# Blocks of at most 64 rows in the expert loop: fp32 matmuls on unsplit weights, with column halves stacked over the partitions

A Trainium2 kernel in Tile, reviewed for correctness before it was run.

## The reference

~~~python
import jax, jax.numpy as jnp
from jax import lax
import numpy as np
D_MODEL = 1024
BATCH = 1
SEQ = 1024
DEPTH = 1
CHUNK = 64
D_MIX = D_MODEL
D_MLSTM = D_MIX // 2
N_MLSTM_HEADS = 4
DH_MLSTM = D_MLSTM // N_MLSTM_HEADS
CONV_W = 4
D_GMLP = D_MIX - D_MLSTM
N_GMLP_GROUPS = 8
DG_GMLP = D_GMLP // N_GMLP_GROUPS
GMLP_BLOCK = 128
D_IN = 4 * D_MLSTM + 2 * N_MLSTM_HEADS + 2 * D_GMLP
N_EXPERT_GROUPS = 4
EXPERTS_PER_GROUP = 8
N_EXPERTS = N_EXPERT_GROUPS * EXPERTS_PER_GROUP
TOP_K = 2
D_FF_EXPERT = 512
MOE_BLOCK = 128
EPS = 1e-6
kernel_name = "hymba_mlstm_gmlp_hiermoe"
def rms_norm(x, g):
    xf = x.astype(jnp.float32)
    y = xf * lax.rsqrt(jnp.mean(xf * xf, axis=-1, keepdims=True) + EPS)
    return (y * g.astype(jnp.float32)).astype(x.dtype)
def head_rms(x):
    xf = x.astype(jnp.float32)
    return xf * lax.rsqrt(jnp.mean(xf * xf, axis=-1, keepdims=True) + EPS)
def causal_depthwise_conv(x, w):
    k = w.shape[0]
    s = x.shape[1]
    xp = jnp.pad(x, ((0, 0), (k - 1, 0), (0, 0)))
    y = w[0] * xp[:, 0:s]
    for i in range(1, k):
        y = y + w[i] * xp[:, i:i + s]
    return y
def mlstm_chunkwise(q, k, v, i_pre, f_pre):
    b_, s_, h_, dh = q.shape
    nc = s_ // CHUNK
    def to_chunks(a):
        a = a.reshape((b_, nc, CHUNK, h_) + a.shape[3:])
        return jnp.moveaxis(a, (1, 3), (0, 2))
    log_f = jax.nn.log_sigmoid(f_pre)
    xs = (to_chunks(q), to_chunks(k), to_chunks(v), to_chunks(i_pre), to_chunks(log_f))
    causal = jnp.tril(jnp.ones((CHUNK, CHUNK), dtype=bool))
    def step(carry, inp):
        c_st, n_st, m_st = carry
        qc, kc, vc, ic, lfc = inp
        bcum = jnp.cumsum(lfc, axis=-1)
        d = jnp.where(causal, bcum[..., :, None] - bcum[..., None, :] + ic[..., None, :], -jnp.inf)
        inter = bcum + m_st[..., None]
        m_t = jnp.maximum(inter, jnp.max(d, axis=-1))
        s = jnp.einsum('bhld,bhsd->bhls', qc, kc) * jnp.exp(d - m_t[..., None])
        w_inter = jnp.exp(inter - m_t)
        numer = jnp.einsum('bhls,bhsd->bhld', s, vc) + w_inter[..., None] * jnp.einsum('bhvd,bhld->bhlv', c_st, qc)
        nq = jnp.sum(s, axis=-1) + w_inter * jnp.einsum('bhd,bhld->bhl', n_st, qc)
        h = numer / jnp.maximum(jnp.abs(nq), jnp.exp(-m_t))[..., None]
        b_last = bcum[..., -1]
        w_state = b_last[..., None] - bcum + ic
        m_new = jnp.maximum(b_last + m_st, jnp.max(w_state, axis=-1))
        decay = jnp.exp(b_last + m_st - m_new)
        ws = jnp.exp(w_state - m_new[..., None])
        c_new = decay[..., None, None] * c_st + jnp.einsum('bhl,bhlv,bhld->bhvd', ws, vc, kc)
        n_new = decay[..., None] * n_st + jnp.einsum('bhl,bhld->bhd', ws, kc)
        return (c_new, n_new, m_new), h
    init = (jnp.zeros((b_, h_, dh, dh), jnp.float32), jnp.zeros((b_, h_, dh), jnp.float32),
            jnp.zeros((b_, h_), jnp.float32))
    _, hs = lax.scan(step, init, xs)
    return jnp.moveaxis(hs, (0, 2), (1, 3)).reshape(b_, s_, h_, dh)
def hybrid_mixer(xn, w_in, conv_qk, b_igate, b_fgate, g_mlstm_out, g_gmlp_v, w_spatial, b_spatial, g_gmlp_out, w_out):
    b_, s_, _ = xn.shape
    hh = N_MLSTM_HEADS
    proj = jnp.einsum('bsd,de->bse', xn, w_in)
    cuts = [2 * D_MLSTM, 3 * D_MLSTM, 4 * D_MLSTM, 4 * D_MLSTM + 2 * hh, 4 * D_MLSTM + 2 * hh + D_GMLP]
    qk, v_m, o_pre, if_pre, u_g, v_g = jnp.split(proj, cuts, axis=-1)
    qk = jax.nn.silu(causal_depthwise_conv(qk, conv_qk))
    q, k = jnp.split(qk.astype(jnp.float32), 2, axis=-1)
    q = q.reshape(b_, s_, hh, DH_MLSTM)
    k = k.reshape(b_, s_, hh, DH_MLSTM) * (DH_MLSTM ** -0.5)
    vm = v_m.astype(jnp.float32).reshape(b_, s_, hh, DH_MLSTM)
    i_pre = if_pre[..., :hh].astype(jnp.float32) + b_igate.astype(jnp.float32)
    f_pre = if_pre[..., hh:].astype(jnp.float32) + b_fgate.astype(jnp.float32)
    h_m = mlstm_chunkwise(q, k, vm, i_pre, f_pre)
    h_m = jax.nn.sigmoid(o_pre.astype(jnp.float32)).reshape(b_, s_, hh, DH_MLSTM) * h_m
    y_m = (head_rms(h_m).reshape(b_, s_, D_MLSTM) * g_mlstm_out.astype(jnp.float32)).astype(xn.dtype)
    nb = s_ // GMLP_BLOCK
    u = jax.nn.gelu(u_g)
    vg = rms_norm(jax.nn.gelu(v_g), g_gmlp_v)
    vb = vg.reshape(b_, nb, GMLP_BLOCK, N_GMLP_GROUPS, DG_GMLP)
    tri = jnp.tril(jnp.ones((GMLP_BLOCK, GMLP_BLOCK), dtype=w_spatial.dtype))
    mix = jnp.einsum('gts,bnsgc->bntgc', w_spatial * tri, vb) + b_spatial.T[:, :, None]
    gated = u.reshape(b_, nb, GMLP_BLOCK, N_GMLP_GROUPS, DG_GMLP) * mix
    y_g = (head_rms(gated).reshape(b_, s_, D_GMLP) * g_gmlp_out.astype(jnp.float32)).astype(xn.dtype)
    y = jnp.concatenate([y_m, y_g], axis=-1)
    return jnp.einsum('bse,ed->bsd', y, w_out)
def hierarchical_moe(xn, w_rg, b_rg, w_re, b_re, w_gate, w_up, w_down):
    b_, s_, d = xn.shape
    t = b_ * s_
    xf = xn.reshape(t, d)
    p_g = jax.nn.softmax((xf @ w_rg).astype(jnp.float32) + b_rg.astype(jnp.float32), axis=-1)
    g_sel = jnp.argmax(p_g, axis=-1)
    p_gsel = jnp.take_along_axis(p_g, g_sel[:, None], axis=-1)[:, 0]
    le = ((xf @ w_re).astype(jnp.float32) + b_re.astype(jnp.float32)).reshape(t, N_EXPERT_GROUPS, EXPERTS_PER_GROUP)
    le = jnp.take_along_axis(le, g_sel[:, None, None], axis=1)[:, 0]
    top_p, top_i = lax.top_k(jax.nn.softmax(le, axis=-1), TOP_K)
    top_p = top_p / jnp.sum(top_p, axis=-1, keepdims=True)
    weights = p_gsel[:, None] * top_p
    experts = (g_sel[:, None] * EXPERTS_PER_GROUP + top_i).astype(jnp.int32)
    n_pairs = t * TOP_K
    e_flat = experts.reshape(-1)
    tok_flat = jnp.repeat(jnp.arange(t, dtype=jnp.int32), TOP_K)
    w_flat = weights.reshape(-1)
    order = jnp.argsort(e_flat)
    e_sorted = e_flat[order]
    counts = jnp.zeros((N_EXPERTS,), jnp.int32).at[e_flat].add(1)
    padded = (counts + MOE_BLOCK - 1) // MOE_BLOCK * MOE_BLOCK
    starts = jnp.cumsum(counts) - counts
    pad_ends = jnp.cumsum(padded)
    pad_starts = pad_ends - padded
    dest = pad_starts[e_sorted] + jnp.arange(n_pairs, dtype=jnp.int32) - starts[e_sorted]
    n_blocks = n_pairs // MOE_BLOCK + N_EXPERTS
    n_rows = n_blocks * MOE_BLOCK
    row_tok = jnp.full((n_rows,), t, jnp.int32).at[dest].set(tok_flat[order])
    row_w = jnp.zeros((n_rows,), jnp.float32).at[dest].set(w_flat[order])
    block_e = jnp.minimum(jnp.searchsorted(pad_ends, jnp.arange(n_blocks, dtype=jnp.int32) * MOE_BLOCK, side='right'),
                          N_EXPERTS - 1)
    x_pad = jnp.concatenate([xf, jnp.zeros((1, d), xf.dtype)], axis=0)
    xb = x_pad[row_tok].reshape(n_blocks, MOE_BLOCK, d)
    def expert_block(args):
        xblk, e = args
        hid = jax.nn.silu(xblk @ w_gate[e]) * (xblk @ w_up[e])
        return hid @ w_down[e]
    yb = lax.map(expert_block, (xb, block_e)).reshape(n_rows, d)
    y = jax.ops.segment_sum(yb * row_w[:, None].astype(yb.dtype), row_tok, num_segments=t + 1)[:t]
    return y.reshape(b_, s_, d)
def setup_inputs(seed: int = 0) -> dict:
    key = jax.random.key(seed)
    ks = jax.random.split(key, 20)
    f32 = jnp.float32
    nrm = lambda k, shape, scale: jax.random.normal(k, shape, f32) * scale
    return {
        "x": nrm(ks[0], (BATCH, SEQ, D_MODEL), 1.0),
        "norm1_g": 1.0 + nrm(ks[1], (DEPTH, D_MODEL), 0.02),
        "w_in": nrm(ks[2], (DEPTH, D_MODEL, D_IN), D_MODEL ** -0.5),
        "conv_qk": nrm(ks[3], (DEPTH, CONV_W, 2 * D_MLSTM), CONV_W ** -0.5),
        "b_igate": nrm(ks[4], (DEPTH, N_MLSTM_HEADS), 0.1),
        "b_fgate": jnp.linspace(3.0, 6.0, N_MLSTM_HEADS, dtype=f32)[None, :] + nrm(ks[5], (DEPTH, N_MLSTM_HEADS), 0.1),
        "g_mlstm_out": 1.0 + nrm(ks[6], (DEPTH, D_MLSTM), 0.02),
        "g_gmlp_v": 1.0 + nrm(ks[7], (DEPTH, D_GMLP), 0.02),
        "w_spatial": nrm(ks[8], (DEPTH, N_GMLP_GROUPS, GMLP_BLOCK, GMLP_BLOCK), 0.5 * GMLP_BLOCK ** -0.5),
        "b_spatial": 1.0 + nrm(ks[9], (DEPTH, N_GMLP_GROUPS, GMLP_BLOCK), 0.01),
        "g_gmlp_out": 1.0 + nrm(ks[10], (DEPTH, D_GMLP), 0.02),
        "w_out": nrm(ks[11], (DEPTH, D_MIX, D_MODEL), D_MIX ** -0.5),
        "norm2_g": 1.0 + nrm(ks[12], (DEPTH, D_MODEL), 0.02),
        "w_router_group": nrm(ks[13], (DEPTH, D_MODEL, N_EXPERT_GROUPS), D_MODEL ** -0.5),
        "b_router_group": nrm(ks[14], (DEPTH, N_EXPERT_GROUPS), 0.01),
        "w_router_expert": nrm(ks[15], (DEPTH, D_MODEL, N_EXPERTS), D_MODEL ** -0.5),
        "b_router_expert": nrm(ks[16], (DEPTH, N_EXPERTS), 0.01),
        "w_gate": nrm(ks[17], (DEPTH, N_EXPERTS, D_MODEL, D_FF_EXPERT), D_MODEL ** -0.5),
        "w_up": nrm(ks[18], (DEPTH, N_EXPERTS, D_MODEL, D_FF_EXPERT), D_MODEL ** -0.5),
        "w_down": nrm(ks[19], (DEPTH, N_EXPERTS, D_FF_EXPERT, D_MODEL), D_FF_EXPERT ** -0.5),
        "final_g": 1.0 + nrm(jax.random.fold_in(key, 99), (D_MODEL,), 0.02),
    }
def reference(x, norm1_g, w_in, conv_qk, b_igate, b_fgate, g_mlstm_out, g_gmlp_v, w_spatial, b_spatial,
              g_gmlp_out, w_out, norm2_g, w_router_group, b_router_group, w_router_expert, b_router_expert,
              w_gate, w_up, w_down, final_g):
    h = x
    for l in range(DEPTH):
        h = h + hybrid_mixer(rms_norm(h, norm1_g[l]), w_in[l], conv_qk[l], b_igate[l], b_fgate[l],
                             g_mlstm_out[l], g_gmlp_v[l], w_spatial[l], b_spatial[l], g_gmlp_out[l], w_out[l])
        h = h + hierarchical_moe(rms_norm(h, norm2_g[l]), w_router_group[l], b_router_group[l],
                                 w_router_expert[l], b_router_expert[l], w_gate[l], w_up[l], w_down[l])
    return rms_norm(h, final_g)
_drawn_inputs = setup_inputs
def setup_inputs(seed=0):
    import zlib
    import numpy as np
    out = dict(_drawn_inputs(seed))
    spreads = {}
    factors = {'b_igate': 64.0,
     'g_mlstm_out': 10.359,
     'g_gmlp_v': 51.568,
     'b_spatial': 64.0,
     'g_gmlp_out': 10.788,
     'b_router_group': 24.626,
     'b_router_expert': 21.091,
     'final_g': 8.064,
     'norm2_g': 5.913}
    for name, (base, spread) in spreads.items():
        noise = np.random.default_rng([zlib.crc32(name.encode()), seed]).standard_normal(out[name].shape)
        drawn = base * np.exp(spread * noise) if base else spread * noise
        out[name] = __import__('jax').numpy.asarray(drawn.astype(out[name].dtype))
    for name, factor in factors.items():
        out[name] = (out[name] * factor).astype(out[name].dtype)
    return out
~~~

## The kernel before

This version passed the check below.

Parts that the change does not touch are left out, as marked.

~~~python
import math
from contextlib import ExitStack
import concourse.bass as bass
import concourse.tile as tile
from concourse import mybir
from concourse.bass import ds
from concourse._compat import with_exitstack
from concourse.masks import make_identity
F32 = mybir.dt.float32
F32R = mybir.dt.float32r
BF16 = mybir.dt.bfloat16
I32 = mybir.dt.int32
U32 = mybir.dt.uint32
AF = mybir.ActivationFunctionType
OP = mybir.AluOpType
AX = mybir.AxisListType
P = 128
T = 1024
D = 1024
KT = D // P
HALF = 512
NHALF = T // HALF
TT = HALF // P
NH = 4
NG = 8
DG = 64
QK0, TM0 = 0, 1024
GW = [412, 412, 412, 410, 410]
G0 = [0, 412, 824, 1236, 1646]
SEG = [("v", 0, 512), ("o", 512, 1024), ("g", 1024, 1032), ("u", 1032, 1544), ("w", 1544, 2056)]
EPS = 1e-6
NE = 32
FF = 512
NEG = -1e30
NEGP = -3e38
NSTAT = 3
NHOT = 2
CAPS = [128, 128, 128, 256, 256] + [128] * 3 + [112] + [104] + [96] * 2 + [88] + [80] * 5 + [64] * 5 + [56] + \
       [48] * 4 + [40] * 3 + [64]
SPL = 4
FG = NE - 2
YS = (5, 7, 9)
E_ = mybir.EngineType
TMS = (E_.DVE, E_.Activation)
MS = (E_.PE, E_.DVE, E_.Activation, E_.Pool)
NXE = 3
RE, RL, RT = 14, 9, 3
XO = 5
XP = 5
SEQ = [
# ... lines 51 to 53 left out
HOOK = [[0, 4, 10, 14], [0, 2, 0, 11]]
TAGS = [n + str(c) for c in (2, 3, 0, 1) for n in "rl"]
HOTS = [10, 16]
PF = [0, 4, 4, 5]
PD = 3
ENGS = (mybir.EngineType.SP, mybir.EngineType.Pool)
KO = [4, 5, 6, 7, 0, 1, 2, 3]
MAXX = 48
CO = [2, 3, 0, 1]
POSR = T + P
SENT = 1 << 20
@with_exitstack
def trunk_kernel(ctx: ExitStack, tc: tile.TileContext, x, norm1_g, w_in, conv_qk, b_igate, b_fgate,
# ... lines 67 to 74 left out
    const = ctx.enter_context(tc.tile_pool(name="const", bufs=1))
    ring = ctx.enter_context(tc.tile_pool(name="ring", bufs=4))
    spl = ctx.enter_context(tc.tile_pool(name="spl", bufs=SPL))
    psum = ctx.enter_context(tc.tile_pool(name="psum", bufs=1, space=bass.MemoryType.PSUM))
    dram = ctx.enter_context(tc.tile_pool(name="dram", bufs=1, space=bass.MemoryType.DRAM))
    rt = ctx.enter_context(tc.tile_pool(name="rt", bufs=1))
    small = ctx.enter_context(tc.tile_pool(name="small", bufs=2))
    def acc():
        return psum.tile([P, 512], F32, name="acc", bufs=5)
    def sm():
        return psum.tile([P, 512], F32, name="sm", bufs=3)
    def chunk(src, n):
        raw = ring.tile([P, 1024], F32, name="raw")
        if len(src.shape) == 3:
            a, b = src.shape[1], src.shape[2]
            nc.sync.dma_start(raw[:, :n].rearrange("p (a b) -> p a b", a=a), src)
        else:
            nc.sync.dma_start(raw[:, :n], src)
        return raw
    def split(raw, n):
        r = spl.tile([P, 1024], F32R, name="wr")
        l = spl.tile([P, 1024], F32R, name="wl")
        nc.scalar.activation(r[:, :n], raw[:, :n], AF.Copy)
        nc.vector.tensor_tensor(l[:, :n], raw[:, :n], r[:, :n].bitcast(F32), op=OP.subtract)
        return r, l
    def mm3(ps, ar, al, br, bl, first, last):
        nc.tensor.matmul(ps, ar, br, start=first, stop=False)
        nc.tensor.matmul(ps, ar, bl, start=False, stop=False)
        nc.tensor.matmul(ps, al, br, start=False, stop=last)
    def rstd_of(ssq, n, w):
        ms = small.tile([P, w], F32, name=f"ms{w}")
        nc.vector.tensor_scalar(ms, ssq, 1.0 / n, EPS, op0=OP.mult, op1=OP.add)
        rs = small.tile([P, w], F32, name=f"rs{w}")
        pin["POOL"] = nc.gpsimd.tensor_tensor(rs, ms, nhalf[:, :w], op=OP.pow)
        return rs
    def rsqrt(x, w):
        y = small.tile([P, w], F32, name=f"ry{w}")
        t = small.tile([P, w], F32, name=f"rt{w}")
# ... lines 113 to 120 left out
    ident = const.tile([P, P], F32, name="ident")
    make_identity(nc, ident)
    nhalf = const.tile([P, 1], F32, name="nhalf")
    nc.gpsimd.memset(nhalf, -0.5)
    stA = ctx.enter_context(ExitStack())
    px = ctx.enter_context(tc.tile_pool(name="px", bufs=1, side="right"))
    ma = stA.enter_context(tc.tile_pool(name="ma", bufs=1, side="right"))
    stB = stA.enter_context(ExitStack())
    mx = stB.enter_context(tc.tile_pool(name="mx", bufs=1, side="right"))
    stX = ctx.enter_context(ExitStack())
    xg = stX.enter_context(tc.tile_pool(name="xg", bufs=1))
# ... lines 132 to 135 left out
    def load_x(hf):
        for t in range(TT):
            a = xg.tile([P, D], F32, name="xt", bufs=4)
# ... lines 139 to 142 left out
    row1 = xg.tile([8, P], F32, name="row1")
    nc.sync.dma_start(row1, norm1_g.rearrange("o (c p) -> (o c) p", p=P))
    load_x(0)
    p1 = sm()
    nc.tensor.transpose(p1[:, :8], row1, ident[:8, :8])
    g1c = mx.tile([P, 8], F32, name="g1c")
    nc.vector.tensor_copy(g1c, p1[:, :8])
    cols = ma.tile([P, 56], F32, name="cols")
# ... lines 151 to 154 left out
    brb = ma.tile([P, 40], F32, name="brb")
    gvb = xg.tile([P, 512], F32, name="gvb")
    g2b = ma.tile([P, D], F32, name="g2b")
    wr = ma.tile([P, KT, 40], F32, name="wr_")
    def late_loads():
        pc = sm()
        nc.tensor.transpose(pc[:, :56], rows, ident[:56, :56])
        nc.vector.tensor_copy(cols, pc[:, :56])
        nc.gpsimd.dma_start(gvb, g_gmlp_v.to_broadcast([P, 512]))
# ... lines 164 to 168 left out
        nc.gpsimd.dma_start(hd[ds(T, P)], g2b)
        nc.vector.tensor_tensor(wr, wr, g2c.unsqueeze(2).to_broadcast([P, KT, 40]), op=OP.mult)
        nc.gpsimd.dma_start(slots3, sent.unsqueeze(1).to_broadcast([P, POSR // P, NE * 4]))
    halo = mx.tile([P, KT, 3], F32, name="halo")
    nc.vector.memset(halo, 0.0)
    hd = dram.tile([T + P, D], F32, name="hd")
    xd = dram.tile([T, D], F32, name="xd")
    Cst = {}
    mprev = {}
    XR, XL = [], []
    for k in range(0, KT, 2):
        r, l = [px.tile([P, 1024], F32R, name=f"{n}{k // 2}").rearrange("p (k t) -> p k t", k=2) for n in "rl"]
        XR += [r[:, 0], r[:, 1]]
        XL += [l[:, 0], l[:, 1]]
    def transposed(xs, k, r, l, sc):
        ps = sm()
        for t in range(TT):
            nc.tensor.transpose(ps[:, t * P:(t + 1) * P], xs[t][:, k * P:(k + 1) * P], ident)
        nc.scalar.activation(r, ps, AF.Copy, scale=sc)
        nc.vector.scalar_tensor_tensor(l, ps, sc, r.bitcast(F32), op0=OP.mult, op1=OP.subtract)
    y = ma.tile([P, TT, D], F32, name="y")
    def norm_x(hf):
        for t in range(TT):
            a = xt[hf, t]
            junk = xg.tile([P, D], BF16, name="junk")
            ssq = small.tile([P, 1], F32, name="ssq1")
# ... lines 195 to 198 left out
            if hf == 0:
                tok = slice(t * P, (t + 1) * P)
                for q in (1, 0):
                    ps = sm()
                    for j in range(4):
                        k = 4 * q + j
                        nc.tensor.transpose(ps[:, j * P:(j + 1) * P], a[:, k * P:(k + 1) * P], ident)
                    for j in range(4):
                        k = 4 * q + j
                        sc = g1c[:, k:k + 1]
                        p = ps[:, j * P:(j + 1) * P]
                        nc.scalar.activation(XR[k][:, tok], p, AF.Copy, scale=sc)
                        nc.vector.scalar_tensor_tensor(XL[k][:, tok], p, sc, XR[k][:, tok].bitcast(F32),
                                                       op0=OP.mult, op1=OP.subtract)
# ... lines 213 to 217 left out
    rows = xg.tile([56, P], F32, name="rows")
# ... lines 219 to 223 left out
    bi = const.tile([4, 1], F32, name="bi")
    bf = const.tile([4, 1], F32, name="bf")
    nc.gpsimd.dma_start(bi, b_igate.rearrange("o h -> h o"))
    nc.gpsimd.dma_start(bf, b_fgate.rearrange("o h -> h o"))
    nc.gpsimd.memset(wr[:, :, 4:8], 0.0)
    nc.gpsimd.memset(brb[:, 4:8], NEGP)
    fold = const.tile([P, P], F32, name="fold")
    for q in range(2):
        nc.gpsimd.tensor_tensor(fold[:, q * 64:(q + 1) * 64], ident[:, 0:64], ident[:, 64:P], op=OP.add)
    sel = mx.tile([P, 4], F32R, name="sel")
    rw = mx.tile([P, HALF], F32R, name="rw")
    nc.vector.tensor_tensor(rw, ident[:, 0:1].to_broadcast([P, HALF]), ident[:, 0:1].to_broadcast([P, HALF]),
                            op=OP.subtract)
    nc.vector.tensor_tensor(sel, ident[:, 0:4], ident[:, 0:4], op=OP.subtract)
    for q in range(4):
        nc.vector.tensor_copy(sel[32 * q:32 * q + 4], ident[0:4, 0:4])
    mneg = mx.tile([P, P], F32, name="mneg")
    nc.gpsimd.memset(mneg, 0.0)
    nc.gpsimd.affine_select(mneg, mneg, pattern=[[1, P]], compare_op=OP.is_ge, fill=NEG, base=0,
                            channel_multiplier=-1)
    tri = xg.tile([P, P], F32, name="tri")
# ... lines 245 to 247 left out
    wsT = xg.tile([P, NG, P], F32, name="wsT")
    def load_spatial():
        for q in range(2):
            wsr = mx.tile([P, 512], F32, name="sq", bufs=2).rearrange("p (g s) -> p g s", g=4)
            nc.gpsimd.dma_start(wsr, w_spatial.rearrange("o g t s -> t (o g) s")[:, 4 * q:4 * q + 4])
            ps = sm()
            for g in range(4):
                nc.tensor.transpose(ps[:, g * P:(g + 1) * P], wsr[:, g], ident)
            nc.vector.tensor_tensor(wsT[:, 4 * q:4 * q + 4], ps.rearrange("p (g t) -> p g t", g=4),
                                    tri.unsqueeze(1).to_broadcast([P, 4, P]), op=OP.mult)
    su = const.tile([P, P], BF16, name="su")
# ... lines 259 to 261 left out
    ones = const.tile([P, P], BF16, name="ones")
    nc.vector.memset(ones, 1.0)
    row128 = const.tile([P, P], BF16, name="row128")
    ioe = row128[:, 0:NE]
    nc.gpsimd.iota(row128, pattern=[[1, P]], base=0, channel_multiplier=0, allow_small_or_imprecise_dtypes=True)
    ioc = const.tile([P, 1], F32, name="ioc")
    nc.gpsimd.iota(ioc, pattern=[[0, 1]], base=0, channel_multiplier=1, allow_small_or_imprecise_dtypes=True)
    ecol = const.tile([NE, 1], BF16, name="ecol")
    nc.vector.tensor_copy(ecol, ioc[:NE])
    keyr = const.tile([NE, NE], F32, name="keyr")
    nc.gpsimd.iota(keyr, pattern=[[-1, NE]], base=NE - 1, channel_multiplier=0, allow_small_or_imprecise_dtypes=True)
    nc.vector.tensor_scalar(keyr[:, 0:NSTAT], keyr[:, 0:NSTAT], 1e6, None, op0=OP.add)
    keyc = const.tile([NE, 1], F32, name="keyc")
    nc.vector.tensor_scalar(keyc, ioc[:NE], -1.0, float(NE - 1), op0=OP.mult, op1=OP.add)
    keyb = const.tile([NE, 1], F32, name="keyb")
    nc.vector.tensor_scalar(keyb, ioc[:NE], float(NSTAT), 1e6, op0=OP.is_lt, op1=OP.mult)
    nc.vector.tensor_tensor(keyc, keyc, keyb, op=OP.add)
    capc = const.tile([NE, 1], F32, name="capc")
    capt = const.tile([NE, 1], F32, name="capt")
# ... lines 281 to 285 left out
    thr = const.tile([P, T // P], F32, name="thr")
    nc.gpsimd.iota(thr, pattern=[[P, T // P]], base=0, channel_multiplier=0, allow_small_or_imprecise_dtypes=True)
    masks = const.tile([P, T // P, NE], BF16, name="masks")
    pay = const.tile([P, T // P, 2, 4], I32, name="pay")
# ... lines 290 to 293 left out
    slots = dram.tile([POSR * NE, 4], I32, name="slots")
    sent = xg.tile([P, NE * 4], I32, name="sent")
# ... lines 296 to 303 left out
    def half_mixer(hf):
        xr, xl = XR, XL
        v1 = mx.tile([P, TT, NH, 129], F32, name="v1")
# ... lines 307 to 309 left out
        gt = mx.tile([P, TT, 8], F32, name="gt")
        def evac(ps, g, t):
            a0, a1 = G0[g], G0[g] + GW[g]
            for nm, s0, s1 in SEG:
                b0, b1 = max(a0, s0), min(a1, s1)
                if b0 >= b1:
                    continue
                src = ps[:, b0 - a0:b1 - a0]
                o0, o1 = b0 - s0, b1 - s0
                if nm == "v":
                    c = o0
                    while c < o1:
                        h = c // P
                        if c % P == 0 and o1 - c >= P:
                            n = (o1 - c) // P
                            nc.vector.tensor_copy(v1[:, t, h:h + n, 0:P],
                                                  src[:, c - o0:c - o0 + n * P].rearrange("p (h e) -> p h e", e=P))
                            c += n * P
                        else:
                            n = min(P - c % P, o1 - c)
                            nc.vector.tensor_copy(v1[:, t, h, c % P:c % P + n], src[:, c - o0:c - o0 + n])
                            c += n
                elif nm == "o":
                    if g == 2:
                        nc.vector.tensor_copy(sg[:, t, o0:o1], src)
                    else:
                        nc.scalar.activation(sg[:, t, o0:o1], src, AF.Sigmoid)
                elif nm == "g":
                    nc.vector.tensor_copy(gt[:, t, o0:o1], src)
                elif nm == "u":
                    nc.scalar.activation(u[:, t, o0:o1], src, AF.Gelu_apprx_tanh)
                else:
                    if not vgt:
                        vgt.append(xg.tile([P, TT, 512], F32, name="vg"))
                    nc.scalar.activation(vgt[0][:, t, o0:o1], src, AF.Gelu_apprx_tanh)
        vgt = []
        def group(g, first=False, hooks={}):
            ps = [acc() for _ in range(TT)]
            n = 2 * GW[g]
            def part(c, w, t):
                for k in (2 * c, 2 * c + 1):
                    o = slice((k % 2) * GW[g], (k % 2 + 1) * GW[g])
                    mm3(ps[t][:, :GW[g]], xr[k][:, t * P:(t + 1) * P], xl[k][:, t * P:(t + 1) * P],
                        w[0][:, o], w[1][:, o], k == KO[0], k == KO[-1])
            def load(c):
                return split(raws.pop(c) if first else w_in_chunk(g, c), n)
            if first:
                with tc.issue_after(pin["X0"].ins):
                    ws = {CO[0]: load(CO[0])}
# ... lines 359 to 374 left out
        def qk(c):
            raw = chunk(w_in2[:, :, QK0 + c * P:QK0 + (c + 1) * P], 1024)
            r, l = split(raw, 1024)
            ps = acc()
            for k in KO:
                mm3(ps, r[:, k * P:(k + 1) * P], l[:, k * P:(k + 1) * P], xr[k], xl[k],
                    k == KO[0], k == KO[-1])
            pre = mx.tile([P, 3 + HALF], F32, name="pre", bufs=2)
# ... lines 383 to 385 left out
            cv = mx.tile([P, HALF], F32, name="qT" if c < NH else "kT", bufs=2)
# ... lines 387 to 392 left out
        def gates():
# ... lines 394 to 397 left out
            tmp = xg.tile([P, TT, 512], F32, name="vg")
            ir, fr, na, m = [tmp[:4, n] for n in range(4)]
            b, wi = [mx.tile([P, 512], F32, name="sq", bufs=2)[:4] for _ in range(2)]
# ... lines 401 to 418 left out
            ml = const.tile([4, 1], F32, name=f"ml{hf}")
# ... lines 420 to 425 left out
            ac = mx.tile([P, TT, 8], F32, name="ac")
# ... lines 427 to 431 left out
        def head_a(h):
# ... lines 433 to 436 left out
            dt = mx.tile([P, TT, P], F32, name="dt", bufs=2)
# ... lines 438 to 442 left out
            qw = mx.tile([P, HALF], F32, name="qw")
            nc.vector.scalar_tensor_tensor(qw, q, P ** -0.5, pw, op0=OP.mult, op1=OP.mult)
            dec = small.tile([P, TT, 1], F32, name="dec")
# ... lines 446 to 449 left out
            kw = mx.tile([P, TT, P], F32, name="kw")
# ... lines 451 to 458 left out
        def head_b(h):
            qw, dec, kw, s = hst[h]
            den = small.tile([P, TT], F32, name="den")
            for cp in range(TT // 2):
# ... lines 463 to 466 left out
                for j in range(2):
# ... lines 468 to 473 left out
                    cn = mx.tile([P, 129], F32, name="C" if c + 1 < TT else f"C{h}", bufs=2 if c + 1 < TT else 1)
# ... lines 475 to 491 left out
        def norm_groups(parts, a, b, w):
            n = a * b
            ssq = small.tile([P, len(parts) * n], F32, name="ssqg")
            for i, yy in enumerate(parts):
                sq = mx.tile([P, 512], F32, name="sq", bufs=2).rearrange("p (a b w) -> p a b w", a=a, w=w)
# ... lines 497 to 504 left out
        def gmlp_a():
            vg = vgt[0]
            for t in range(TT):
                junk = xg.tile([P, D], BF16, name="junk")
                ssq = small.tile([P, 1], F32, name="ssq1")
# ... lines 510 to 551 left out
        ys = [y[:, t] for t in range(TT)]
        def wo(c, nh):
            return split(chunk(w_out2[:, 2 * c:2 * c + 2, nh * 512:(nh + 1) * 512], 1024), 1024)
        def part(po, c, w, t):
# ... lines 556 to 561 left out
        def reload():
            for t in range(TT):
                nc.sync.dma_start(ys[t], x2[ds((hf * TT + t) * P, P)])
            if last:
                stB.close()
                lp[0] = stA.enter_context(tc.tile_pool(name="lp", bufs=1, side="right"))
# ... lines 568 to 629 left out
    lga = ma.tile([P, T // P, 40], F32, name="lga")
# ... lines 631 to 635 left out
    def scaled(g, h, q, eng=None):
        if q == 0:
            t = g % TT
            xns[g] = yl[0][t - 1] if t else ring.tile([P, 1024], F32, name="raw")
# ... lines 640 to 647 left out
    def flip(g, h, q):
# ... lines 649 to 652 left out
        xk[g, q] = (lp[0] or mx).tile([P, 512], F32, name="qT" if q else "kT", bufs=1 if lp[0] else 2)
        nc.scalar.activation(xk[g, q], ps, AF.Copy)
        if q == 0:
            sq2[g] = small.tile([P, 2], F32, name="sq2")
        nc.scalar.activation(ps, h[:, q * 512:(q + 1) * 512], AF.Square, accum_out=sq2[g][:, q:q + 1])
    def logits_c(g):
        ssq = small.tile([P, 1], F32, name="ssq1")
# ... lines 660 to 663 left out
    def logits(g, h):
# ... lines 665 to 668 left out
        for q in range(2):
            hv = slice(q * 512, (q + 1) * 512)
            xn = mx.tile([P, TT, P], F32, name="dt", bufs=2).rearrange("p a b -> p (a b)")
            nc.vector.scalar_tensor_tensor(xn, h[:, hv], rs, g2b[:, hv], op0=OP.mult, op1=OP.mult)
            nc.gpsimd.dma_start(xd[ds(g * P, P), hv], xn)
    def last_out(g0, ys, piece, hv):
        def normed(t):
            rs = logits_c(g0 + t)
# ... lines 677 to 725 left out
    tokens = rt.tile([P, T // P], F32, name="tokens")
    nc.vector.tensor_scalar(tokens, thr, ioc, None, op0=OP.add)
    idxs = rt.tile([P, T // P, 2], I32, name="idxs")
    tokc = rt.tile([P, NSTAT], F32, name="tokc")
    nc.vector.memset(tokc, 0.0)
    toki = rt.tile([P, NSTAT], I32, name="toki")
    tokf = rt.tile([P, 1 + T // P], BF16, name="tokf")
# ... lines 733 to 735 left out
    def rtile(w, name, dt=F32):
        return rt.tile([P, w], dt, name=name, bufs=2)
# ... lines 738 to 777 left out
    def route_so(t):
# ... lines 779 to 783 left out
        for e in range(NSTAT):
            so = rt.tile([P, P], BF16, name="so", bufs=NSTAT)
# ... lines 786 to 812 left out
    zcol = const.tile([4, 1], F32, name="zcol")
    nc.vector.memset(zcol, 0.0)
    nx = rt.tile([1, 1], I32, name="nx")
    tab = rt.tile([1, 2, MAXX], I32, name="tab")
    perm = rt.tile([1, NE], I32, name="perm")
    def ranks():
# ... lines 819 to 823 left out
        key = lp[0].tile([NE, NE], F32, name="key")
        nc.vector.scalar_tensor_tensor(key, pc_[:NE, :NE], float(NE), keyr, op0=OP.mult, op1=OP.add)
        kc = rt.tile([NE, 1], F32, name="kc")
        nc.vector.scalar_tensor_tensor(kc, pc_[:NE, NE:NE + 1], float(NE), keyc, op0=OP.mult, op1=OP.add)
        rk = rt.tile([NE, 1], F32, name="rk")
        nc.vector.tensor_scalar(key, key, kc, None, op0=OP.is_gt)
        nc.vector.tensor_reduce(rk, key, axis=AX.X, op=OP.add)
        oh = lp[0].tile([NE, NE], BF16, name="ohp")
        nc.vector.tensor_scalar(oh, ioe[:NE], rk, None, op0=OP.is_equal)
        nc.tensor.matmul(pc_[:1, 64:64 + NE], ecol, oh, start=True, stop=True)
        nc.vector.tensor_copy(perm, pc_[:1, 64:64 + NE])
        cnt = rt.tile([MAXX, NE], F32, name="cnt")
        nc.vector.tensor_copy(cnt, pc_[:MAXX, :NE])
        return cnt, rk
    def block_list(mo, cnt, rk):
        pc_ = sm()
        nc.tensor.matmul(pc_[:MAXX, :NE], rk.to_broadcast([NE, MAXX]), ident[:NE, :NE], start=True, stop=True)
        M = MAXX
        scr = yo_tile()
# ... lines 843 to 848 left out
        nc.vector.tensor_scalar(tmp[:NE], rr[:NE], ioc[:NE], None, op0=OP.is_equal)
        nc.tensor.matmul(pc_[:M, NE:2 * NE], capc.to_broadcast([NE, M]), tmp[:NE], start=True, stop=True)
        nc.vector.tensor_copy(cap, pc_[:M, NE:2 * NE])
        nc.vector.tensor_tensor(cnt, cnt, cap, op=OP.subtract)
# ... lines 853 to 871 left out
        pt = sm()
        nc.tensor.transpose(pt[:1, 0:M], es, ident[:M, :M])
        nc.tensor.transpose(pt[:1, M:2 * M], bs, ident[:M, :M])
        nc.vector.tensor_copy(tab, pt[:1, :2 * M].rearrange("p (a b) -> p a b", a=2))
    wg4 = w_gate.rearrange("o e (k p) f -> (o e) p k f", p=P)
# ... lines 877 to 882 left out
    cnt_, own = [0], [-1]
    skip = [False]
    def open_ring(q):
        rings[q] = ctx.enter_context(tc.tile_pool(name="ring_" + q, bufs=depth[q]))
    def slot():
        while skip[0] and cyc[cnt_[0] % len(cyc)] == "ring":
            cnt_[0] += 1
        c = cyc[cnt_[0] % len(cyc)]
        cnt_[0] += 1
        if c == "tail":
            own[0] += 1
            return px.tile([P, 1024], F32R, name=TAGS[XO + own[0] % RT]).bitcast(F32)
        return rings[c].tile([P, 1024], F32, name="raw")
    def wchunk(src, eng=None, pin=False, tag=None):
        raw = px.tile([P, 1024], F32R, name=tag).bitcast(F32) if tag else slot()
        d = (eng or nc.sync).dma_start(raw.rearrange("p (a b) -> p a b", a=src.shape[1]), src)
        if pin:
            tc.keep_in_program_order(d)
        return raw
    def sources(e, m):
        w4 = (wg4, wu4, wd4)[m]
        z = w4[e] if isinstance(e, int) else w4[ds(e, 1)].rearrange("o p k f -> p (o k) f")
        return [z[:, 2 * c:2 * c + 2] for c in range(4)] if m < 2 else [z[:, k:k + 1] for k in range(4)]
    early = sources(0, 0) + sources(0, 1)
    for e in range(1, NSTAT):
        early += sources(e, 0) + sources(e - 1, 2) + sources(e, 1)
    first, early = early[XP:XP + XO], early[:XP] + early[XP + XO:]
    ready, held = [], []
    def prefetch_first():
        for i in range(XO):
            ready[XP + i] = wchunk(first[i], nc.sync, True, TAGS[i])
    def feed():
        while early:
            ready.append(wchunk(early.pop(0)))
    def prefetch(n, late=True, eng=None):
        while len(ready) < n and early:
            if len(ready) == XP:
                ready.extend([None] * XO)
            ready.append(wchunk(early.pop(0), eng or nc.sync, late))
# ... lines 922 to 925 left out
    mo = ctx.enter_context(tc.tile_pool(name="mo", bufs=2, side="right"))
    xes = [mo.tile([P, D], F32, name=f"xe{i}", bufs=1) for i in range(NXE)]
    for a in xes[NSTAT:]:
        nc.scalar.activation(a, nhalf[:, 0:1].to_broadcast([P, D]), AF.Copy)
    slots5 = slots.rearrange("(b e) w -> b e w", e=NE)
    ngat = [0]
    def fetch(e, base, n, a=None):
        sx_ = mo.tile([P, 1, 4], I32, name="sx_", bufs=8)
        if n <= P // 2:
            for q in range(2):
                nc.gpsimd.dma_start(sx_[q * P // 2:(q + 1) * P // 2], slots5[base:base + P // 2][:, ds(e, 1)])
        else:
            rows_ = slots5[base:base + n] if isinstance(base, int) else slots5[ds(base, n)]
            nc.gpsimd.dma_start(sx_[:n], rows_[:, ds(e, 1)])
        if a is None:
            a = xes[ngat[0] % NXE]
            ngat[0] += 1
        at = toki[:n, e:e + 1] if isinstance(e, int) else sx_[:n, 0, 0:1]
        nc.gpsimd.indirect_dma_start(out=a[:n], out_offset=None, in_=xd,
                                     in_offset=bass.IndirectOffsetOnAxis(ap=at, axis=0),
                                     bounds_check=T - 1, oob_is_err=False)
        return a, sx_, n
    def split_ps(ps, r, l):
        nc.scalar.activation(r, ps, AF.Copy)
        nc.vector.tensor_tensor(l, ps, r.bitcast(F32), op=OP.subtract)
    H = P // 2
    def passes(ps, x, r, l, first, last):
        if len(x) == 2:
            mm3(ps, x[0], x[1], r, l, first, last)
        else:
            nc.tensor.matmul(ps, x[0], r, start=first, stop=False)
            nc.tensor.matmul(ps, x[0], l, start=False, stop=last)
    turns = {"xe": 0, "h": 0, "yo": 0}
    def opair(kt, name):
        turns[name] += 1
        if kt == KT:
            if turns[name] % 2:
                return [mo.tile([P, kt, P], F32R, name=name + q, bufs=1) for q in "rl"]
            return [px.tile([P, 1024], F32R, name=TAGS[q]).rearrange("p (k t) -> p k t", t=P) for q in range(2)]
        a = px.tile([P, 1024], F32R, name=TAGS[4 - 2 * (turns[name] % 2)]).rearrange("p (k t) -> p k t", t=P)
        return a[:, :kt], a[:, kt:]
    def yo_tile():
        turns["yo"] += 1
        if turns["yo"] % 2:
            return mo.tile([P, D], F32, name="yo", bufs=1)
        return px.tile([P, D], F32R, name=TAGS[3]).bitcast(F32)
    def operand(ps, n, kt, name):
        r, l = opair(kt, name)
        if n > H:
            w = 512 // P
            for q in range(kt // w):
                split_ps(ps[q].rearrange("p (k t) -> p k t", t=P), r[:, w * q:w * (q + 1)], l[:, w * q:w * (q + 1)])
            return [(r[:, k], l[:, k]) for k in range(kt)]
        x = r
        split_ps(ps[0][:, :kt * H].rearrange("p (k t) -> p k t", t=H), x[:, :, 0:H], x[:, :, H:P])
        return [(x[:, k],) for k in range(kt)]
    class Expert:
        def __init__(self, blks, take):
            self.blks, self.take, self.n = blks, take, len(blks)
        def prep(self):
            self.xs = []
            for xe, _, n in self.blks:
                w = P if n > H else H
                per = 512 // w
                ps = []
                for k in range(KT):
                    if k % per == 0:
                        ps.append(sm())
                    nc.tensor.transpose(ps[-1][:, k % per * w:(k % per + 1) * w], xe[:w, k * P:(k + 1) * P],
                                        ident[:w, :w])
                self.xs.append(operand(ps, n, KT, "xe"))
        def half(self, hook=None):
            ps = [acc() for _ in self.blks]
            for c in range(4):
                r, l = split(self.take(), 1024)
                for b in range(self.n):
                    for j in range(2):
                        k = 2 * c + j
                        passes(ps[b], self.xs[b][k], r[:, j * 512:(j + 1) * 512], l[:, j * 512:(j + 1) * 512],
                               k == 0, k == KT - 1)
                if hook and c == 1:
                    hook()
            return ps
        def gate(self, hook=None):
            self.ps = self.half(hook)
        def silu(self):
            self.hid = []
            for b in range(self.n):
                hid = mo.tile([P, FF], F32, name="hid", bufs=2)
                src = self.ps[b]
                if self.blks[b][2] <= H:
                    nc.scalar.activation(hid, src, AF.Copy)
                    src = acc()
                    nc.tensor.matmul(src, fold, hid, start=True, stop=True)
                nc.scalar.activation(hid, src, AF.Silu)
                self.hid.append(hid)
        def up(self):
            ps = self.half()
            for b, (_, sx, n) in enumerate(self.blks):
                h = self.hid[b]
                if n <= H:
                    nc.vector.scalar_tensor_tensor(h, h, sx.bitcast(F32)[:, 0, 2:3], ps[b], op0=OP.mult, op1=OP.mult)
                else:
                    nc.vector.tensor_tensor(h, h, ps[b], op=OP.mult)
        def turn(self):
            self.hs = []
            for b, (_, _, n) in enumerate(self.blks):
                ps = sm()
                for j in range(4):
                    h = self.hid[b][:, j * P:(j + 1) * P]
                    if n <= H:
                        nc.tensor.matmul(ps[:, j * H:(j + 1) * H], h, fold[:, :H], start=True, stop=True)
                    else:
                        nc.tensor.transpose(ps[:, j * P:(j + 1) * P], h, ident)
                self.hs.append(operand([ps], n, 4, "h"))
        def down(self):
            self.pd = [[acc(), acc()] for _ in self.blks]
            for k in range(4):
                r, l = split(self.take(), 1024)
                for b in range(self.n):
                    for nh in range(2):
                        x, hv = self.hs[b][k], slice(nh * 512, (nh + 1) * 512)
                        if len(x) == 2:
                            mm3(self.pd[b][nh], x[0], x[1], r[:, hv], l[:, hv], k == 0, k == 3)
                        else:
                            mm3(self.pd[b][nh][:H], x[0][:, 0:H], x[0][:, H:P], r[:, hv], l[:, hv], k == 0, k == 3)
        def add(self):
            for b, (_, sx, n) in enumerate(self.blks):
                yo = yo_tile()
                for nh in range(2):
                    hv, pd = slice(nh * 512, (nh + 1) * 512), self.pd[b][nh]
                    if n <= H:
                        nc.scalar.activation(yo[:n, hv], pd[:n], AF.Copy)
                    else:
                        nc.scalar.activation(yo[:n, hv], pd[:n], AF.Copy, scale=sx.bitcast(F32)[:n, 0, 2:3])
                nc.gpsimd.indirect_dma_start(out=hd, out_offset=bass.IndirectOffsetOnAxis(ap=sx[:n, 0, 1:2], axis=0),
                                             in_=yo[:n], in_offset=None, bounds_check=T + P - 1, oob_is_err=True,
                                             compute_op=OP.add)
    def reg(ap, hi):
# ... lines 1065 to 1070 left out
    for r in order:
        todo += [(r, b, min(P, CAPS[r] - b)) for b in range(0, CAPS[r], P)]
    blks, ids, left = {}, {}, [0]
    def ahead():
        while todo and left[0] < NXE:
            r, base, n = todo.pop(0)
            if r not in ids:
                ids[r] = r if r < NSTAT else reg(perm[0:1, r:r + 1], NE - 1)
            blks.setdefault(r, []).append(fetch(ids[r], base, n))
            left[0] += 1
    def take():
        return ready.pop(0)
    def general(buf):
        nreg = nc.values_load(nx[0:1, 0:1], min_val=0, max_val=MAXX,
                              skip_runtime_bounds_check_because="a sum of 32 counts over 128 rows of 2048")
        with tc.For_i(0, nreg, 1) as i:
            ei = reg(tab[0:1, 0, ds(i, 1)], NE - 1)
            raws = []
            def load(m):
                for z in sources(ei, m):
                    raw = ring.tile([P, 1024], F32, name="raw")
                    nc.sync.dma_start(raw.rearrange("p (a b) -> p a b", a=z.shape[1]), z)
                    raws.append(raw)
            ex = Expert([fetch(ei, reg(tab[0:1, 1, ds(i, 1)], T), P, buf)], lambda: raws.pop(0))
            ex.prep()
# ... lines 1096 to 1109 left out
    for i, r in enumerate(order):
        last = i + 1 == NE
        if i == 0:
            ahead()
            feed()
            cur = Expert(blks[r], take)
            cur.prep()
        if i + 1 == FG:
            row8 = blks[r][0][0][:8, 0:P]
            nc.gpsimd.dma_start(row8, final_g.rearrange("(c p) -> c p", p=P))
        if i == FG:
            skip[0] = True
            fgb = slot()
            skip[0] = False
            for q in range(2):
                ps = sm()
                for c in range(4):
                    nc.tensor.matmul(ps[:, c * P:(c + 1) * P],
                                     ident[:8, 4 * q + c:4 * q + c + 1].to_broadcast([8, P]), row8,
                                     start=True, stop=True)
                nc.scalar.activation(fgb[:, q * 512:(q + 1) * 512], ps, AF.Copy)
        if i == NE - 1:
            (_, sx, n), = blks[order[NE - 1]]
            slot_of = small.tile([P, 1], F32, name="sxf")
            nc.gpsimd.tensor_copy(slot_of[:n], sx[:n, 0, 0:1])
            hot = blks[order[NE - 2]][0][0].bitcast(BF16)[:, :T].rearrange("p (t i) -> p t i", i=P)
            for t in range(T // P):
                nc.gpsimd.tensor_scalar(hot[:n, t], row128[:n], float(t * P), slot_of[:n], op0=OP.add, op1=OP.is_equal)
        while loads and loads[0][0] <= i:
# ... lines 1139 to 1141 left out
            if (e, m) == (NSTAT - 1, 2):
                ready.extend(held)
                del early[:len(held)]
            feed()
        with ExitStack() as st:
            if i == 0:
                st.enter_context(tc.issue_after(pin["TOK"].ins))
                st.enter_context(tc.issue_after(pin["ACT"].ins))
            cur.gate(prev.turn if prev else None)
        if prev:
            prev.down()
# ... lines 1153 to 1155 left out
        def following():
            left[0] -= cur.n
            ahead()
            ex = Expert(blks[order[i + 1]], take)
            ex.prep()
            return ex
        if not last and cur.n + len(blks[order[i + 1]]) <= 2:
            nxt = following()
        cur.up()
        if not last and nxt is None:
            nxt = following()
        prev, cur = cur, nxt
        if last:
            cnt = sm()
            for t in range(T // P):
                nc.tensor.matmul(cnt[:, t:t + 1], hot[:n, t], ones[:n, 0:1], start=True, stop=True)
            keep = mo.tile([P, T // P], I32, name="keep", bufs=1)
            nc.vector.scalar_tensor_tensor(keep, cnt[:, :T // P], float(SENT), tokens, op0=OP.mult, op1=OP.add)
        if i == 2:
            block_list(mo, *rk)
    (_, sx, n), = prev.blks
    general(prev.blks[0][0])
    fin = [slot() for _ in range(T // P)]
    for t in range(T // P):
        nc.sync.dma_start(fin[t], hd[ds(t * P, P)])
    rows_ = xes[0]
    nc.gpsimd.indirect_dma_start(out=rows_[:n], out_offset=None, in_=hd,
                                 in_offset=bass.IndirectOffsetOnAxis(ap=sx[:n, 0, 1:2], axis=0),
                                 bounds_check=T + P - 1, oob_is_err=True)
    prev.turn()
    prev.down()
    def rstd_rows(a, n, junk):
        ssq = small.tile([P, 1], F32, name="ssq1")
        nc.scalar.activation(junk[:n], a[:n], AF.Square, accum_out=ssq[:n])
        ms = small.tile([P, 1], F32, name="ms1")
        nc.vector.tensor_scalar(ms[:n], ssq[:n], 1.0 / D, EPS, op0=OP.mult, op1=OP.add)
        rs = mo.tile([P, 1], F32, name="rsf", bufs=4)
# ... lines 1193 to 1195 left out
    def stage_a(t):
        outs[t] = slot()
        rss[t] = rstd_rows(fin[t], P, outs[t])
    def put(src, at):
        d = nc.gpsimd.indirect_dma_start(out=out2, out_offset=bass.IndirectOffsetOnAxis(ap=at, axis=0), in_=src,
                                         in_offset=None, bounds_check=T - 1, oob_is_err=False)
        for o in stores:
            tc.declare_no_dep(d.ins, o.ins, reason="every row of the output has one writer")
# ... lines 1204 to 1228 left out
_INS = ["x", "norm1_g", "w_in", "conv_qk", "b_igate", "b_fgate", "g_mlstm_out", "g_gmlp_v", "w_spatial",
        "b_spatial", "g_gmlp_out", "w_out", "norm2_g", "w_router_group", "b_router_group",
        "w_router_expert", "b_router_expert", "w_gate", "w_up", "w_down", "final_g"]
_OUTS = [((1, 1024, 1024), "float32")]
def kernel(**inputs):
# ... lines 1234 to 1240 left out
    for name in _INS:
        a = _np.ascontiguousarray(inputs[name])
        arrays[f"in_{name}_dram"] = a
        args.append(nc.dram_tensor(f"in_{name}_dram", a.shape, _mybir.dt.from_np(a.dtype), kind="ExternalInput").ap())
    for i, (shape, dtype) in enumerate(_OUTS):
        dt = _mybir.dt.from_np(_np.dtype(dtype))
        args.append(nc.dram_tensor(f"out_{i}_dram", shape, dt, kind="ExternalOutput").ap())
# ... lines 1248 to 1253 left out
~~~

## The change

Experts whose block holds at most 64 rows stop splitting each weight chunk into a rounded part and a remainder. They multiply the raw fp32 chunk by an fp32 operand of 64 columns. The two column halves of each product go to PSUM partitions 0-63 and 64-127, so gate, up and down each need one bank and the `fold` matmuls disappear. This relieves ScalarE and VectorE of the split work, while larger blocks keep the three-pass form.

~~~diff
--- before.py
+++ after.py
@@ -226,11 +226,8 @@
     nc.gpsimd.dma_start(bi, b_igate.rearrange("o h -> h o"))
     nc.gpsimd.dma_start(bf, b_fgate.rearrange("o h -> h o"))
     nc.gpsimd.memset(wr[:, :, 4:8], 0.0)
     nc.gpsimd.memset(brb[:, 4:8], NEGP)
-    fold = const.tile([P, P], F32, name="fold")
-    for q in range(2):
-        nc.gpsimd.tensor_tensor(fold[:, q * 64:(q + 1) * 64], ident[:, 0:64], ident[:, 64:P], op=OP.add)
     sel = mx.tile([P, 4], F32R, name="sel")
     rw = mx.tile([P, HALF], F32R, name="rw")
     nc.vector.tensor_tensor(rw, ident[:, 0:1].to_broadcast([P, HALF]), ident[:, 0:1].to_broadcast([P, HALF]),
                             op=OP.subtract)
@@ -948,14 +945,12 @@
     def split_ps(ps, r, l):
         nc.scalar.activation(r, ps, AF.Copy)
         nc.vector.tensor_tensor(l, ps, r.bitcast(F32), op=OP.subtract)
     H = P // 2
-    def passes(ps, x, r, l, first, last):
-        if len(x) == 2:
-            mm3(ps, x[0], x[1], r, l, first, last)
-        else:
-            nc.tensor.matmul(ps, x[0], r, start=first, stop=False)
-            nc.tensor.matmul(ps, x[0], l, start=False, stop=last)
+    def halves(ps, x, w, first, last):
+        n = w.shape[1] // 2
+        for q in range(2):
+            nc.tensor.matmul(ps[q * H:(q + 1) * H, :n], x, w[:, q * n:(q + 1) * n], start=first, stop=last)
     turns = {"xe": 0, "h": 0, "yo": 0}
     def opair(kt, name):
         turns[name] += 1
         if kt == KT:
@@ -975,14 +970,16 @@
             w = 512 // P
             for q in range(kt // w):
                 split_ps(ps[q].rearrange("p (k t) -> p k t", t=P), r[:, w * q:w * (q + 1)], l[:, w * q:w * (q + 1)])
             return [(r[:, k], l[:, k]) for k in range(kt)]
-        x = r
-        split_ps(ps[0][:, :kt * H].rearrange("p (k t) -> p k t", t=H), x[:, :, 0:H], x[:, :, H:P])
-        return [(x[:, k],) for k in range(kt)]
+        x = r.bitcast(F32).rearrange("p k t -> p (k t)")[:, :kt * H]
+        nc.scalar.activation(x, ps[0][:, :kt * H], AF.Copy)
+        at = range(kt) if kt == KT else (0, 2, 1, 3)
+        return [(x[:, a * H:(a + 1) * H],) for a in at]
     class Expert:
         def __init__(self, blks, take):
             self.blks, self.take, self.n = blks, take, len(blks)
+            self.small = blks[0][2] <= H
         def prep(self):
             self.xs = []
             for xe, _, n in self.blks:
                 w = P if n > H else H
@@ -996,66 +993,69 @@
                 self.xs.append(operand(ps, n, KT, "xe"))
         def half(self, hook=None):
             ps = [acc() for _ in self.blks]
             for c in range(4):
-                r, l = split(self.take(), 1024)
+                w = self.weights()
                 for b in range(self.n):
                     for j in range(2):
-                        k = 2 * c + j
-                        passes(ps[b], self.xs[b][k], r[:, j * 512:(j + 1) * 512], l[:, j * 512:(j + 1) * 512],
-                               k == 0, k == KT - 1)
+                        k, f = 2 * c + j, slice(j * 512, (j + 1) * 512)
+                        if self.small:
+                            halves(ps[b], self.xs[b][k][0], w[:, f], k == 0, k == KT - 1)
+                        else:
+                            mm3(ps[b], *self.xs[b][k], w[0][:, f], w[1][:, f], k == 0, k == KT - 1)
                 if hook and c == 1:
                     hook()
             return ps
+        def weights(self):
+            raw = self.take()
+            return raw if self.small else split(raw, 1024)
         def gate(self, hook=None):
             self.ps = self.half(hook)
         def silu(self):
             self.hid = []
             for b in range(self.n):
                 hid = mo.tile([P, FF], F32, name="hid", bufs=2)
-                src = self.ps[b]
-                if self.blks[b][2] <= H:
-                    nc.scalar.activation(hid, src, AF.Copy)
-                    src = acc()
-                    nc.tensor.matmul(src, fold, hid, start=True, stop=True)
-                nc.scalar.activation(hid, src, AF.Silu)
+                f = FF // 2 if self.small else FF
+                nc.scalar.activation(hid[:, :f], self.ps[b][:, :f], AF.Silu)
                 self.hid.append(hid)
         def up(self):
             ps = self.half()
             for b, (_, sx, n) in enumerate(self.blks):
                 h = self.hid[b]
-                if n <= H:
-                    nc.vector.scalar_tensor_tensor(h, h, sx.bitcast(F32)[:, 0, 2:3], ps[b], op0=OP.mult, op1=OP.mult)
+                if self.small:
+                    f = slice(0, FF // 2)
+                    nc.vector.scalar_tensor_tensor(h[:, f], h[:, f], sx.bitcast(F32)[:, 0, 2:3], ps[b][:, f],
+                                                   op0=OP.mult, op1=OP.mult)
                 else:
                     nc.vector.tensor_tensor(h, h, ps[b], op=OP.mult)
         def turn(self):
             self.hs = []
             for b, (_, _, n) in enumerate(self.blks):
                 ps = sm()
-                for j in range(4):
-                    h = self.hid[b][:, j * P:(j + 1) * P]
-                    if n <= H:
-                        nc.tensor.matmul(ps[:, j * H:(j + 1) * H], h, fold[:, :H], start=True, stop=True)
-                    else:
-                        nc.tensor.transpose(ps[:, j * P:(j + 1) * P], h, ident)
+                for j in range(2 if self.small else 4):
+                    nc.tensor.transpose(ps[:, j * P:(j + 1) * P], self.hid[b][:, j * P:(j + 1) * P], ident)
                 self.hs.append(operand([ps], n, 4, "h"))
         def down(self):
-            self.pd = [[acc(), acc()] for _ in self.blks]
+            if self.small:
+                pd = acc()
+                self.pd = [[pd[:H], pd[H:]]]
+            else:
+                self.pd = [[acc(), acc()] for _ in self.blks]
             for k in range(4):
-                r, l = split(self.take(), 1024)
+                w = self.weights()
+                if self.small:
+                    halves(pd, self.hs[0][k][0], w, k == 0, k == 3)
+                    continue
                 for b in range(self.n):
                     for nh in range(2):
-                        x, hv = self.hs[b][k], slice(nh * 512, (nh + 1) * 512)
-                        if len(x) == 2:
-                            mm3(self.pd[b][nh], x[0], x[1], r[:, hv], l[:, hv], k == 0, k == 3)
-                        else:
-                            mm3(self.pd[b][nh][:H], x[0][:, 0:H], x[0][:, H:P], r[:, hv], l[:, hv], k == 0, k == 3)
+                        hv = slice(nh * 512, (nh + 1) * 512)
+                        mm3(self.pd[b][nh], *self.hs[b][k], w[0][:, hv], w[1][:, hv], k == 0, k == 3)
         def add(self):
             for b, (_, sx, n) in enumerate(self.blks):
                 yo = yo_tile()
                 for nh in range(2):
                     hv, pd = slice(nh * 512, (nh + 1) * 512), self.pd[b][nh]
-                    if n <= H:
+                    if self.small:
                         nc.scalar.activation(yo[:n, hv], pd[:n], AF.Copy)
                     else:
                         nc.scalar.activation(yo[:n, hv], pd[:n], AF.Copy, scale=sx.bitcast(F32)[:n, 0, 2:3])
                 nc.gpsimd.indirect_dma_start(out=hd, out_offset=bass.IndirectOffsetOnAxis(ap=sx[:n, 0, 1:2], axis=0),
~~~

## The check

The check is the build for the chip, then a run in the instruction-level simulator with its race detector on. The run must end, and the outputs must be finite and agree with the reference within bounds. The ways it can end:

A. it passes
B. a data race: two accesses to the same memory (SBUF, PSUM or DRAM) that nothing orders, a PSUM bank conflict among them
C. a semaphore race: a wait that different increments can meet, or an increment or clear that is not ordered with a wait and can change what the wait sees
D. deadlock or hang: instructions wait on each other for ever, whether the build finds the cycle, the simulator stops, or the run times out
E. NaN or inf turns up in an output or on the way
F. wrong values: finite, but they differ from the reference by more than the check allows
G. a read of memory that was never written or still holds another tile's data, or an access out of bounds
H. the build refuses the kernel: no space, an operand or instruction that the hardware rules do not allow, or a check of the builder such as low-precision accumulation
I. the chip stops the program with an error

## The review, before the run

**Layout of the hidden values (highest risk).** In `half`, `w[:, f]` has 512 columns, so `halves` uses n = 256. Partitions 0-63 hold hidden columns 0-255 of the 64 rows, and partitions 64-127 hold columns 256-511.

`turn` transposes two 128-column pieces. Piece j gives 64 columns of hidden tile j, then 64 columns of hidden tile j + 2. The blocks of 64 are therefore hidden tiles 0, 2, 1, 3. `at = ... (0, 2, 1, 3)` takes k=1 from block 2 and k=2 from block 1, which is right. For `kt == KT`, prep lays eight 64-column transposes in order, so `range(kt)` is right.

**Routing weight.** `up` multiplies all 128 partitions by `sx.bitcast(F32)[:, 0, 2:3]`. For `n <= P // 2`, `fetch` loads the same 64 slot rows into both partition halves, so the lower half has the right weights. `add` then applies no scale, as before.

**PSUM written-bits.** Two accumulation groups are open in one bank: `start=first` at k=0 for q=0, then for q=1, then alternating. The Trainium skill's PSUM page says that a starting matmul clears bits over the bank times the 32-partition quadrants it writes. Partitions 0-63 are quadrants 0-1 and 64-127 are quadrants 2-3, so the second start leaves the first group's bits alone. Each group spans eight k steps (four in `down`), with start only on k=0.

**Matmul rules.** Each output is 64 partitions starting at 0 or 64, a legal column tile. N is 256 or 512 fp32, within one bank. Operands are fp32 on both sides: `x` is an fp32 view of the F32R tile, and `raw` is fp32 in both branches of `slot()`. The earlier `fold` matmul was already fp32 with N=512.

**Unwritten bytes.** `hid` is written and read only in columns 0-255. The operand tile is written and read only in its first `kt * H` columns. Both partition halves of `ps[:, :256]` and of `pd` are written. An unused `l` tile from `opair` existed for small blocks before, too. Rows n..63 of `xe` hold stale finite data, as before, and only `[:n]` leaves in `add`.

**Weight slots.** A small expert's raw chunk is now released by PE rather than by the two split instructions. For the small experts, chunks are loaded in take order: gate of e, down of e-1, up of e. PE consumes them in that order. A load into a slot that a small expert's chunk last held waits for the matmuls on that older chunk, and those need older loads, an operand and an `acc` bank. No path leads back to a younger chunk. The last expert's down chunks stay live across `general` in both versions, because their consumers were already written after it. The number of `slot()` calls is unchanged.

**Banks.** For a small expert, gate takes one `acc`, the extra one in `silu` is gone, and down takes one instead of two. Demand on the five buffers only falls. The readers of `ps` and `pd` are Tile accesses of the same tile, so they are ordered after the matmuls.

**Mixed sizes.** `self.small` looks at `blks[0]` only. Caps of at most 64 give one block, and caps of 256 give two of 128, so one flag suffices. `down` uses `self.hs[0]`, which matches. `general` passes P and takes the large path. `mm3(..., *self.xs[b][k], w[0][:, f], w[1][:, f], ...)` has the right seven arguments.

**Partition shift.** In `add`, `pd[:n]` for nh=1 starts at PSUM partition 64, while `yo[:n, hv]` starts at 0. Input and output have separate start partitions, and `sel[32 * q:32 * q + 4]` from `ident[0:4]` already shifts on VectorE. At most 64 partitions from 64 stays in range.

**Numerics.** A plain fp32 product is no less accurate than the three F32R passes. Routing is computed earlier and is untouched.

**Least trusted place.** The part not shown after the last `prev.down()` now receives `prev.pd[0][1]` at partition 64. If VectorE adds it to `rows_[:n]`, one input is PSUM and one SBUF. The hang rule and the back end's start-partition check concern SBUF inputs, so that should stand. The interleaved column tiles come next.

Chances: A 0.87, B 0.01, C 0.01, D 0.03, E 0.01, F 0.03, G 0.01, H 0.03, I 0.00.

Forecast: A.

## The result

The version passed the check. It also gave the right result on a Trainium2 chip.

## Why

The version passed the check and gave the right result on the chip. No earlier try is shown, and no run with a part left out, so the reasons below come from the code.

**Two open groups in one bank.** `halves` starts a group at partitions 0-63 and then one at 64-127 of the same bank, and alternates between them over eight k steps (four in `down`). The Trainium skill's PSUM page says that a starting matmul clears the written-bits of the bank only in the 32-partition quadrants it writes. The two groups own quadrants 0-1 and 2-3, so neither start touches the other. With the halves of gate or up side by side in columns on the same 64 partitions, the second start would have cleared the first group's bits. On the chip the first group's k=0 product would then have been overwritten at k=1, giving finite wrong values (not run).

**Order of the hidden tiles.** The gate output holds hidden columns 0-255 on partitions 0-63 and 256-511 on 64-127. Transposing its first 128 columns gives tile 0 beside tile 2; the second transpose gives tile 1 beside tile 3. `at = range(kt) if kt == KT else (0, 2, 1, 3)` fetches tile 1 from block 2 and tile 2 from block 1. Plain `range(kt)` for both cases would have paired tiles 1 and 2 with each other's rows of `w_down`; every shape would still have fitted (not run).

**Routing weight on both halves.** `up` multiplies 128 partitions by `sx.bitcast(F32)[:, 0, 2:3]`. For small blocks `fetch` writes the same 64 slot rows to both halves of `sx_`, with `for q in range(2):`. The lower half therefore carries the weight of the same row. Had only `sx_[:n]` been loaded, partitions from n on would have been unwritten in that tile.

**Unwritten bytes.** Small blocks write only 256 of 512 columns of `hid` and of the gate and up banks. Each reader is narrowed to match: `f = FF // 2 if self.small else FF` in `silu`, `f = slice(0, FF // 2)` in `up`, and `2 if self.small else 4` transposes in `turn`. Leaving four transposes would have read columns of `hid` that this tile never wrote (not run).

**Weight slots.** A small expert's raw chunk is now read by PE, where `split` used to read it. Chunks are taken in written order, gate of the current expert, down of the previous one, up of the current one. The matmuls on a chunk need that chunk, an operand, a PSUM tile and the earlier matmuls of their group. No visible wait leads back to a younger chunk, and the run ended.

**Bank count.** A small expert needs one `acc` for gate, one for up and one for down. Before, it also took one for the folded value and two for down. Demand on the five buffers falls.

**One flag per expert.** `self.small` looks at `blks[0][2]` only. Caps above 128 are 256, which give two blocks of 128; every cap of at most 64 gives one block. A cap such as 176 would make blocks of 128 and 48, and the flag would then misjudge the second.

The evidence does not settle how the accuracy of an fp32 matmul compares with the split F32R passes. It shows only that the outputs stay within the bounds. It also does not show whether the change saves time.

## On a chip

A simulator pass alone leaves open whether the silicon treats written-bits per bank and quadrant as the two stacked groups need, and whether two column tiles may write one bank; the Trainium skill's PSUM page supports both for trn2. Here the chip run also gave the right result, though nothing shown says how often it was run or at what speed.

## The review in hindsight

The forecast was right. Two steps decided it: "Partitions 0-63 are quadrants 0-1 and 64-127 are quadrants 2-3", which closed the risk of two starts in one bank, and the count that ends in "The blocks of 64 are therefore hidden tiles 0, 2, 1, 3", which confirmed the index table.

Two supports were weaker than they read. "A plain fp32 product is no less accurate than the three F32R passes" was asserted with no page or run behind it; only the result shows that the values stay within bounds.

For the partition shift in `add`, the review pointed to `sel[32 * q:32 * q + 4]`, a VectorE copy. The new shift, from PSUM partition 64 to SBUF partition 0, is made by `nc.scalar.activation`, so that precedent was for another engine. The shift held in the run.

## What to carry to other kernels

When two accumulation groups are open at once in one PSUM bank, list the 32-partition quadrants each one writes; on trn2 both may use a start flag only if the lists do not meet. When a product is stacked over partitions and then transposed, write out which block holds which contraction tile and compare it with the index table. Follow the narrower width through every reader, and check that per-partition scalars are filled on all partitions now in use.
